# A change to a kernel

A Trainium2 kernel in raw Bass. Each change is traced through the code before it is run; then its result is given, and at the end why.

## The inputs

From the reference program:

~~~python
D_MODEL = 1024
BATCH = 1
SEQ = 256
DEPTH = 2
GRID_W = 64
CTX_LEN = 256
EPS = 1e-6
N_BRANCH = 4
BRANCH_W = 512
POOL_GROUPS = 4
POOL_GC = BRANCH_W // POOL_GROUPS
POOL_WINDOWS = (2, 4, 8, 16)
DIFF_HEADS = 4
DIFF_DH = 64
DIFF_DV = BRANCH_W // DIFF_HEADS
DIFF_QBLOCK = 128
ROPE_BASE = 10000.0
SGU_GROUPS = 4
SGU_GC = BRANCH_W // SGU_GROUPS
SGU_CHUNK = 128
NA_HEADS = 8
NA_DH = BRANCH_W // NA_HEADS
NA_WIN_R = 8
NA_WIN_C = 16
N_EXPERTS = 16
EC_CAPACITY = 2
D_EXPERT = 1024
COL_SIZES = (
    DIFF_HEADS * 2 * DIFF_DH,
    BRANCH_W,
    BRANCH_W,
    BRANCH_W,
    DIFF_HEADS * 2 * DIFF_DH,
    BRANCH_W,
    BRANCH_W,
    BRANCH_W,
    BRANCH_W,
    N_BRANCH * D_MODEL,
)
KV_COLS = sum(COL_SIZES[:4])
IN_COLS = sum(COL_SIZES)
kernel_name = "hybrid_gated_branch_dit_block"
_drawn_inputs = setup_inputs
def setup_inputs(seed: int = 0) -> dict:
    key = jax.random.key(seed)
    ks = jax.random.split(key, 24)
    nrm = lambda k, shape, s: jax.random.normal(k, shape, jnp.float32) * s
    D, L, E, F = D_MODEL, DEPTH, N_EXPERTS, D_EXPERT
    return {
        'x': nrm(ks[0], (BATCH, SEQ, D), 1.0),
        'c': nrm(ks[1], (BATCH, D), 1.0),
        'ctx': nrm(ks[2], (BATCH, CTX_LEN, D), 1.0),
        'c_ctx': nrm(ks[3], (D,), 1.0),
        'w_mod': nrm(ks[4], (L, D, 6 * D), 0.5 * D ** -0.5),
        'b_mod': nrm(ks[5], (L, 6 * D), 0.02),
        'norm1_g': 1.0 + nrm(ks[6], (L, D), 0.02),
        'norm2_g': 1.0 + nrm(ks[7], (L, D), 0.02),
        'w_in': nrm(ks[8], (L, D, IN_COLS), D ** -0.5),
        'pool_w': nrm(ks[9], (L, POOL_GROUPS, POOL_GC, POOL_GC), POOL_GC ** -0.5),
        'pool_scale': 1.0 + nrm(ks[10], (L, BRANCH_W), 0.1),
        'diff_lambda': nrm(ks[11], (L, 4, DIFF_DH), 0.1),
        'diff_subln_g': 1.0 + nrm(ks[12], (L, DIFF_DV), 0.02),
        'sgu_norm_g': 1.0 + nrm(ks[13], (L, BRANCH_W), 0.02),
        'sgu_w': nrm(ks[14], (L, SGU_GROUPS, SGU_CHUNK, SGU_CHUNK), SGU_CHUNK ** -0.5),
        'sgu_b': 1.0 + nrm(ks[15], (L, SGU_GROUPS, SGU_CHUNK), 0.1),
        'na_rpb': nrm(ks[16], (L, NA_HEADS, 2 * NA_WIN_R - 1, 2 * NA_WIN_C - 1), 0.1),
        'w_br': nrm(ks[17], (L, N_BRANCH, BRANCH_W, D), BRANCH_W ** -0.5),
        'w_out': nrm(ks[18], (L, D, D), D ** -0.5),
        'router_w': nrm(ks[19], (L, D, E), D ** -0.5),
        'moe_w1': nrm(ks[20], (L, E, D, F), D ** -0.5),
        'moe_w3': nrm(ks[21], (L, E, D, F), D ** -0.5),
        'moe_w2': nrm(ks[22], (L, E, F, D), F ** -0.5),
        'final_g': 1.0 + nrm(ks[23], (D,), 0.02),
    }
def setup_inputs(seed=0):
    import zlib
    import numpy as np
    out = dict(_drawn_inputs(seed))
    spreads = {}
    factors = {'norm1_g': 5.33,
     'norm2_g': 5.848,
     'diff_lambda': 3.451,
     'diff_subln_g': 8.0,
     'sgu_norm_g': 8.0,
     'sgu_b': 3.22,
     'na_rpb': 8.0,
     'final_g': 2.908}
    for name, (base, spread) in spreads.items():
        noise = np.random.default_rng([zlib.crc32(name.encode()), seed]).standard_normal(out[name].shape)
        drawn = base * np.exp(spread * noise) if base else spread * noise
        out[name] = __import__('jax').numpy.asarray(drawn.astype(out[name].dtype))
    for name, factor in factors.items():
        out[name] = (out[name] * factor).astype(out[name].dtype)
    return out
~~~

## The kernel

This version passes the check below. Parts that the changes do not touch are left out, as marked.

~~~python
import math
from contextlib import ExitStack
import numpy as np
import concourse.bass as bass
from concourse import mybir
D = 1024
T = 256
L = 2
GRID_W = 64
BW = 512
NBR = 4
E = 16
# ... lines 13 to 17 left out
KD = D // 128
NEG = -1.0e30
NSLOT = 6
ESLOT = 12
GROUPS = [("su", "f", 3584), ("sv", "t", 4096), ("pz", "f", 3072), ("dk", "f", 0), ("dv", "t", 512),
# ... lines 23 to 25 left out
NW = 4 * len(GROUPS)
NC_ALL = NW + NBR * KD + KD
MERGE_ORDER = (0, 2, 1, 3)
C_ID, C_FLIP, C_PERM = 0, 128, 256
C_COS, C_SIN = 384, 640
C_TRI, C_ONE = 896, 1024
C_IOTA, C_MASK = 1152, 1184
# ... lines 33 to 39 stand in the diff
S_ALL = 48
# ... lines 41 to 73 left out
        self.sem, self.per_layer = sem, per_layer
    def at(self, layer, count):
        return self.sem, sum(self.per_layer[:layer]) + count
# ... lines 77 to 88 left out
        units.append(dict(u, bank=4 + na % 4, order=na))
# ... lines 90 to 115 left out
    blocks = attention_blocks(l)
    nb = len(blocks)
# ... lines 118 to 128 left out
def mod_steps(l):
    first = [(l, q) for q in range(3 * KD, 5 * KD)] + ([(l + 1, q) for q in range(2 * KD)] if l + 1 < L else [])
    second = [(l, q) for q in range(2 * KD, 3 * KD)] + [(l, q) for q in range(5 * KD, 6 * KD)]
    return first, second
def merge_steps(l):
    first, second = mod_steps(l)
    half, slots = 2 * KD, attention_slots(l)
    steps, m = [], 0
    for n in range(NBR * KD):
# ... lines 138 to 143 left out
        u["mod"] = [(m_ + (0 if n < half else len(first)), todo[m_])
# ... lines 145 to 150 stand in the diff
    ALU = mybir.AluOpType
    AX = mybir.AxisListType
    ds = bass.ds
    ctx = ExitStack()
    with ctx:
        def sb(name, shape, dt=f32, where=ctx):
            return where.enter_context(nc.sbuf_tensor(name, shape, dt))
        def signal(name, *per_layer):
            return Signal(ctx.enter_context(nc.semaphore(name)), list(per_layer))
        def counter(name):
            return ctx.enter_context(nc.semaphore(name))
# ... lines 162 to 164 left out
        cst = sb("cst", [128, C_ALL])
        par = sb("par", [128, P_ALL])
# ... lines 167 to 169 left out
        work = sb("work", [128, 9, 512])
        small = sb("small", [128, 256])
        cond = sb("cond", [128, KD, 32])
# ... lines 173 to 179 stand in the diff
        msk = sb("msk", [128, 2, 2 * E])
        place = sb("place", [128, 2, 2, E])
        with ExitStack() as mixers:
            wr = sb("wr", [128, 2, 2, 1024], f32r, mixers)
            hTr = sb("hTr", [128, 2, KD, 2 * T], f32r, mixers)
# ... lines 185 to 187 left out
        PS = ctx.enter_context(nc.psum_tensor("PS", [128, 8, 512], f32))
        def unit_of(i, n=1):
            return arena[:, i:i + n, :].rearrange("p a b -> p (a b)")
# ... lines 191 to 193 left out
        branches = unit_of(0, 4).rearrange("p (i k t) -> p i k t", i=NBR, k=4)
        nab = nab_all[:, :].rearrange("p (h n) -> p h n", h=8)
        x_flat = x[:, :, :].rearrange("p a b -> p (a b)")
        mT = [x_flat[:, :].rearrange("p (k t) -> p k t", k=KD), x_flat[:, 2 * D:].rearrange("p (k t) -> p k t", k=KD)]
        g1b = unit_of(6).rearrange("p (a b) -> p a b", a=2)
        htmp = unit_of(6).rearrange("p (a b) -> p a b", a=4)
# ... lines 200 to 219 left out
        ss, ms, rstd = small[:, 0:4], small[:, 4:8], small[:, 8:12]
        half = small[:, 12:16]
        nmx = small[:, 16:20].rearrange("p (a b) -> p a b", a=2)
# ... lines 223 to 232 left out
        p_t = work[:, 0:4, :].rearrange("p (a b) c -> p a b c", a=2)
# ... lines 234 to 239 stand in the diff
        loaded = [counter(f"slot_loaded{i}") for i in range(NSLOT)]
# ... lines 241 to 243 left out
        x_loaded = counter("x_loaded")
# ... lines 245 to 249 left out
        MOD0 = 2 * KD
        MS = [MOD0 + sum(len(x_) for x_ in mod_steps(0)), sum(len(x_) for x_ in mod_steps(1))]
        mod_sum = signal("mod_sum", *MS)
# ... lines 253 to 265 stand in the diff
        tmp_dve = signal("tmp_dve", *[2 * n for _, _, n in norms[:4]])
        h_hi = signal("h_hi", *[4 * n for _, _, n in norms[:4]])
        h_lo = signal("h_lo", *[4 * n for _, _, n in norms[:4]])
        w_hi = signal("w_hi", NC_ALL, NC_ALL)
        w_lo = signal("w_lo", NC_ALL, NC_ALL)
        chunk_sum = signal("chunk_sum", NC_ALL, NC_ALL)
        rw_hi = signal("rw_hi", 1, 1)
# ... lines 273 to 277 left out
        dve_step = counter("dve_step")
# ... lines 279 to 288 left out
        BL = [attention_blocks(l) for l in range(L)]
        NB = [len(b) for b in BL]
        TU = [tr_units(l) for l in range(L)]
        scores = signal("scores", *NB)
        maxes = signal("maxes", *NB)
        exps = signal("exps", *NB)
        probs = signal("probs", *NB)
        tr_made = signal("tr_made", *[len(u) for u, _ in TU])
        at_act = signal("at_act", *[n["act"] for _, n in TU])
# ... lines 298 to 304 left out
        NM = NBR * KD
        projs = signal("projs", NM, NM)
        sigs = signal("sigs", NM, NM)
        gated = signal("gated", NM, NM)
        merged = signal("merged", NM, NM)
        m_hi = signal("m_hi", KD, KD)
# ... lines 311 to 317 stand in the diff
        aff_ready = signal("aff_ready", 1, 1)
# ... lines 319 to 351 left out
        def item(kind, l, idx, release):
            item_at[kind, l, idx] = (len(items) % NSLOT, len(items) // NSLOT)
            items.append((kind, l, idx, release))
# ... lines 355 to 369 stand in the diff
                if n < MOD0:
                    return 0, n
                n -= MOD0
# ... lines 373 to 378 stand in the diff
            n = {"act": 0, "dve": 0}
# ... lines 380 to 384 left out
        def _(sync):
# ... lines 386 to 390 left out
            def load_items(lo, hi):
                for n in range(lo, hi):
# ... lines 393 to 408 left out
                    elif idx < NW + NM:
# ... lines 410 to 412 left out
                        dst = dst.rearrange("p (k n) -> p k n", k=KD)
                    else:
                        src = w_out_v[l, idx - NW - NM]
                    sync.dma_start(dst, src).then_inc(loaded[n % NSLOT], 16)
# ... lines 417 to 425 stand in the diff
                at_item = end
# ... lines 427 to 446 left out
        def _(pe):
            def mm(o, a, b, first, last):
                return nc.tensor.matmul(o, a, b, start=first, stop=last)
            def take(key):
                slot, use = item_at[key]
                pe.wait_ge(loaded[slot], 16 * (use + 1))
                return ring[:, slot, :]
            def three(o, wh, wl, ah, al, first, last, weights_move):
                if weights_move:
                    mm(o, ah, wh, first, False)
                    mm(o, ah, wl, False, False)
                    return mm(o, al, wh, False, last)
                mm(o, wh, ah, first, False)
                mm(o, wh, al, False, False)
                return mm(o, wl, ah, False, last)
# ... lines 462 to 480 left out
                        i.then_inc(mod_cols.sem, 1)
# ... lines 482 to 494 stand in the diff
                        nc.tensor.matmul(o[32 * j:32 * j + 32, :], cond[:, k, :], w[:, k * 128:(k + 1) * 128],
                                         start=(kk == 0), stop=(kk == 1 and j > 0), tile_position=(0, 32 * j),
                                         skip_group_check=True)
# ... lines 498 to 505 stand in the diff
                            for j in range(2):
                                i = nc.tensor.transpose(PS[:, 4 * s + kp, kk * T + j * 128:kk * T + (j + 1) * 128],
                                                        xn[:, 2 * s + j, (2 * kp + kk) * 128:(2 * kp + kk + 1) * 128],
                                                        ident)
                        i.then_inc(xt_ready.sem, 1)
# ... lines 511 to 525 stand in the diff
                for u in units:
# ... lines 527 to 600 left out
                def values(b):
                    kind, s, qt, h = blocks[b]
                    nkt, m0 = (4, 0) if s == 0 else (2, 2)
                    g = b // 4
                    if b % 4 == 0 and g >= 1:
                        pe.wait_ge(*o_norm.at(l, g))
                    mine = [u for u in tr if u["kind"] == "p" and u["b"] == b]
                    for u in mine:
                        pe.wait_ge(*own(u, at_act, at_dve).at(l, u["nth"]))
                    for u in mine:
                        w = 128 // len(mine)
                        c = h * 128 + u["a"] * w
                        v = region["dv"] if kind == "diff" else region["nv"]
                        for kt in range(nkt):
                            i = mm(PS[:, 4, c:c + w], at[:, u["t"] % 2, kt * 128:(kt + 1) * 128],
                                   v[:, m0 + kt, c:c + w], kt == 0, kt == nkt - 1)
                    i.then_inc(pv.sem, 1)
# ... lines 618 to 623 left out
                    i.then_inc(tr_made.sem, 1)
# ... lines 625 to 635 stand in the diff
                done = MOD0 if l == 0 else 0
                open_mod = None
# ... lines 638 to 670 stand in the diff
                for s in range(7):
                    pe.sem_inc(e_freed[s], 1)
# ... lines 673 to 687 left out
                pe.wait_ge(*mix_sum.at(l, 2 * NT[l]))
                pe.sem_inc(chunk_sum.sem, 1)
# ... lines 690 to 707 stand in the diff
                                            aff[:, j, 0:NS, :].rearrange("p a b -> p (a b)"), ident)
# ... lines 709 to 785 left out
        def _(act):
# ... lines 787 to 790 left out
            def high(l, j):
                if j >= NC_ALL:
                    return
                slot, use = item_at["chunk", l, j]
                act.wait_ge(loaded[slot], 16 * (use + 1))
# ... lines 796 to 825 stand in the diff
                tok = NS * T
                if l:
                    act.wait_ge(*comb_x.at(l - 1, 2 * NT[l - 1] * NP[l - 1]))
# ... lines 829 to 838 stand in the diff
                n_aux = 0
# ... lines 840 to 918 left out
# ... lines 919 to 931 stand in the diff
                                act.wait_ge(*gate_bc.at(l, bc + 1))
                                dst = g1b[:, s, (q % KD) * 128:(q % KD + 1) * 128] if q // KD == 2 else \
# ... lines 934 to 936 left out
                for _, (ml, q) in MERGE[l][-1]["mod"]:
                    for s in range(streams(ml) if q // KD == 2 else 1):
                        act.wait_ge(*gate_bc.at(l, bc + 1))
                        dst = g1b[:, s, (q % KD) * 128:(q % KD + 1) * 128] if q // KD == 2 else \
                            g2r[:, (q % KD) * 128:(q % KD + 1) * 128]
                        nc.scalar.activation(dst, PS[:, bc % 2, 0:128], ACT.Copy).then_inc(gate_rows.sem, 1)
                        bc += 1
# ... lines 944 to 960 stand in the diff
# ... lines 961 to 978 left out
        def _(pool):
            steps = [0]
            def step(ins):
                steps[0] += 1
                ins.then_inc(pool_step, 1)
                pool.wait_ge(pool_step, steps[0])
# ... lines 985 to 993 left out
# ... lines 994 to 999 stand in the diff
            for l in range(L):
                NS = streams(l)
                tok = NS * T
# ... lines 1003 to 1010 stand in the diff
# ... lines 1011 to 1038 left out
                pool.tensor_tensor(tb, tb, cst[:, C_MASK:C_MASK + GRID_W].unsqueeze(1).broadcast_to([128, 48, GRID_W]),
                                   ALU.add).then_inc(bias_masked.sem, 1)
# ... lines 1041 to 1050 stand in the diff
            def step(ins):
                steps[0] += 1
                ins.then_inc(dve_step, 1)
                dve.wait_ge(dve_step, steps[0])
            def low(l, j):
                if j >= NC_ALL:
                    return
                slot, _ = item_at["chunk", l, j]
                dve.wait_ge(*w_hi.at(l, j + 1))
                nc.vector.tensor_tensor(wr[:, j % 2, 1, :], ring[:, slot, :], wr[:, j % 2, 0, :].bitcast(f32),
# ... lines 1061 to 1067 stand in the diff
                g0 = (S_N1 if norm == 0 else S_N2) + KD * ml
                step(nc.vector.tensor_scalar(modA[:, norm, :, :], cols[:, 1, :, :], 1.0, None, ALU.add))
# ... lines 1070 to 1114 stand in the diff
                step(nc.vector.tensor_tensor(lt, lp[:, :, 0, :], lp[:, :, 1, :], ALU.mult))
                nc.vector.reduce_sum(lam[:, 0:2], lt, axis=AX.X).then_inc(lam_prod.sem, 1)
# ... lines 1117 to 1124 left out
                for pos, u in enumerate(units):
# ... lines 1126 to 1180 left out
                    if u["kind"] == "w" and u["name"] == "pz" and u["ch"] == 3:
                        dve.wait_ge(*v_rstd.at(l, 1))
                        for m in range(2 * NS):
                            nc.vector.tensor_scalar(v_[:, m, :], v_[:, m, :], vmv[:, m, 0:1], vrstd[:, m:m + 1],
                                                    ALU.subtract, ALU.mult).then_inc(v_norm.sem, 1)
# ... lines 1186 to 1199 stand in the diff
                        nk = 2 * T if s == 0 else T
                        dve.wait_ge(*exps.at(l, b + 1))
                        if kind == "diff":
# ... lines 1203 to 1207 left out
                            nc.vector.scalar_tensor_tensor(out=p_t[:, b % 2, 0, 0:nk], in0=p_t[:, b % 2, 1, 0:nk],
                                                           scalar=r_[:, 1:2], in1=p_t[:, b % 2, 0, 0:nk],
                                                           op0=ALU.mult, op1=ALU.add).then_inc(probs.sem, 1)
# ... lines 1211 to 1216 stand in the diff
                        nkt = 4 if blocks[u["b"]][1] == 0 else 2
# ... lines 1218 to 1243 left out
                                .then_inc(o_norm.sem, 1)
# ... lines 1245 to 1294 stand in the diff
                                     negate=True).then_inc(r_max.sem, 1)
                dve.wait_ge(*r_exp.at(l, NT[l]))
                step(nc.vector.reciprocal(rinv[:, 0:NT[l]], rsum[:, 0:NT[l]]))
                for m in range(NT[l]):
                    ins = nc.vector.tensor_scalar(aff[:, m % 2, m // 2, :], rex[:, m, :], rinv[:, m:m + 1], None, ALU.mult)
# ... lines 1300 to 1377 left out
    par = np.zeros((L, 128, P_ALL), np.float32)
# ... lines 1379 to 1393 left out
    d.update(par=par, stay=stay, cst=shape_constants(), final_g=np.ascontiguousarray(wide(a["final_g"])))
# ... lines 1395 to 1406 left out
~~~

## The check

Each version is built for the chip and then run in the instruction-level simulator with its race detector on. The run must end, and the outputs must be finite and agree with the reference within bounds. A version can fail by a data race, a semaphore race, a deadlock, NaN or inf, wrong values, a read of memory that it has not written, or a refusal by the build. The simulator fills memory that was never written with NaN and refuses most reads of bytes that still belong to an earlier tile.

## Change 1, to the kernel above

~~~diff
--- before.py
+++ after.py
@@ -33,7 +33,8 @@
 C_SELC, C_SELR, C_SELY = 1248, 1250, 1506
 C_CNT = 1634
 C_ALL = C_CNT + 4 * 16
-P_POOLW, P_SGUW, P_SGUB, P_LAM, P_RW = 0, 512, 1024, 1536, 1792
+P_POOLW, P_SGUW, P_RW, P_SGUB, P_LAM = 0, 512, 1024, 1152, 1664
+RW_COLS = KD * E + 128 - E
 P_PSC, P_SUBG, P_SGUG = 1920, 1924, 1925
 P_ALL = 1929
 S_N1, S_N2, S_C = 0, 16, 32
@@ -145,6 +146,13 @@
                     for m_ in range(at_ * len(todo) // half, (at_ + 1) * len(todo) // half)]
         steps.append(u)
     return steps
+def unit_events(u):
+    events = [("gates", 0), ("gates", 1), ("proj", None)] + [("mod", m) for m in u["mod"]]
+    n, k, order = len(u["att"]), len(events), []
+    for i, e in enumerate(events):
+        order.append(e)
+        order += [("att", u["att"][j]) for j in range(n) if (j + 1) * k // n - 1 == i]
+    return order
 def build(nc, A, out):
     f32, f32r = mybir.dt.float32, mybir.dt.float32r
     ACT = mybir.ActivationFunctionType
@@ -173,7 +181,7 @@
         modp = sb("modp", [128, 2, 128])
         modA = sb("modA", [128, 2, 2, KD])
         modB = sb("modB", [128, 2, 2, KD])
-        rwr = sb("rwr", [128, 2, 128], f32r)
+        rwr = sb("rwr", [128, 2, RW_COLS], f32r)
         selp = sb("selp", [128, 256])
         rex = sb("rex", [128, 4, E])
         aff = sb("aff", [128, 2, 2, E])
@@ -234,6 +242,7 @@
         at = work[:, 4:6, :]
         on = work[:, 6, :]
         sgt = work[:, 7:9, :]
+        mix_tmp = lambda c: unit_of(7)[:, 1024 + 512 * (c % 2):1536 + 512 * (c % 2)]
         vtmp = work[:, 7:9, :]
         NT = [2 * streams(l) for l in range(L)]
         norms = [(0, 0, 2), (0, 1, streams(0)), (1, 0, 2), (1, 1, streams(1)), (2, 0, 1)]
@@ -253,13 +262,13 @@
         mod_part = signal("mod_part", *MS)
         mod_cols = signal("mod_cols", 3, 1)
         mod_ready = signal("mod_ready", 3, 1)
+        MODULATED = [(0, 1), (0, 2), (0, 3), (1, 1)]
         NGB = [KD * streams(l) + KD for l in range(L)]
         gate_bc = signal("gate_bc", *NGB)
         gate_rows = signal("gate_rows", *NGB)
         NN = [2 * n for _, _, n in norms]
         sq_done = signal("sq_done", *NN)
-        ms_done = signal("ms_done", *[1] * 5)
-        rstd_done = signal("rstd_done", *[1] * 5)
+        rstd_done = signal("rstd_done", *[n for _, _, n in norms])
         xn_ready = signal("xn_ready", *NN)
         xt_ready = signal("xt_ready", *[4 * n for _, _, n in norms[:4]])
         tmp_act = signal("tmp_act", *[2 * n for _, _, n in norms[:4]])
@@ -311,7 +320,10 @@
         m_lo = signal("m_lo", KD, KD)
         x_back = counter("x_back")
         mix_sum = signal("mix_sum", *[2 * n for n in NT])
+        mix_gated = signal("mix_gated", *[2 * n for n in NT])
         mix_x = signal("mix_x", *[2 * n for n in NT])
+        logitsT = signal("logitsT", 1, 1)
+        logits_copied = signal("logits_copied", 1, 1)
         logits = signal("logits", 1, 1)
         r_max = signal("r_max", 1, 1)
         r_exp = signal("r_exp", *NT)
@@ -355,15 +367,15 @@
         for n in range(MOD0):
             item("mod", 0, n, mod_sum.at(0, n + 1))
         for l in range(L):
-            for q in range(NW):
+            for q in range(NW + 2):
                 item("chunk", l, q, w_lo.at(l, q + 1))
             done = MOD0 if l == 0 else 0
             for u in MERGE[l]:
-                item("chunk", l, NW + u["n"], w_lo.at(l, NW + u["n"] + 1))
                 item("br", l, u["n"], projs.at(l, u["n"] + 1))
+                item("chunk", l, NW + u["n"] + 2, w_lo.at(l, NW + u["n"] + 3))
                 for m_, _ in u["mod"]:
                     item("mod", l, done + m_, mod_sum.at(l, done + m_ + 1))
-            for k in range(KD):
+            for k in range(2, KD):
                 item("chunk", l, NW + NM + k, w_lo.at(l, NW + NM + k + 1))
         def mod_of(l, n):
             if l == 0:
@@ -373,6 +385,8 @@
             first, second = mod_steps(l)
             return (first + second)[n]
         block = ctx.enter_context(nc.Block())
+        def mod_bank(l, n):
+            return 5 + n % 2 if l == 0 and n < MOD0 else 7
         def own(u, a, d):
             return a if u["by"] == "act" else d
         def last_of(units, name, kind):
@@ -417,9 +431,10 @@
             sync.dma_start(stay[:, :], A["stay"]).then_inc(consts_loaded, 16)
             sync.dma_start(cst[:, :], A["cst"]).then_inc(consts_loaded, 16)
             sync.dma_start(bm[:, :, :], A["b_mod"].rearrange("l (a b) -> a l b", b=128)).then_inc(consts_loaded, 16)
+            load_items(0, 4)
             sync.dma_start(x[:, 0:2, :], A["x"].rearrange("o (m p) d -> p (o m) d", p=128)).then_inc(x_loaded, 16)
             sync.dma_start(x[:, 2:4, :], A["ctx"].rearrange("o (m p) d -> p (o m) d", p=128)).then_inc(x_loaded, 16)
-            at_item = 0
+            at_item = 4
             for l in range(L):
                 end = max(n for n, it in enumerate(items) if it[1] == l) + 1
                 load_items(at_item, end)
@@ -482,13 +497,16 @@
             def mod_chunk(l, n):
                 ml, q = mod_of(l, n)
                 w = take(("mod", l, n))
-                if n:
+                start = l == 0 and n < MOD0
+                if start and n >= 2:
+                    pe.wait_ge(*mod_part.at(l, n - 1))
+                elif n and not start:
                     pe.wait_ge(*mod_part.at(l, n))
                 if l == 0 and n == MOD0:
                     pe.wait_ge(*mod_ready.at(0, 1))
                 if n == (MOD0 if l == 0 else 0) + len(mod_steps(l)[0]):
                     pe.wait_ge(*mod_ready.at(l, 3 if l == 0 else 1))
-                o = PS[:, 7, 0:128]
+                o = PS[:, mod_bank(l, n), 0:128]
                 for kk in range(2):
                     for j in range(4):
                         k = 4 * kk + j
@@ -498,8 +516,8 @@
                 nc.tensor.matmul(o[0:2, :], cst[0:48, C_ID + q:C_ID + q + 1].broadcast_to([48, 2]), bm[:, ml, :],
                                  start=False, stop=True, tile_position=(0, 0), skip_group_check=True)\
                     .then_inc(mod_sum.sem, 1)
-            def transposes(nn, n_streams):
-                for s in range(n_streams):
+            def transposes(nn, of_streams):
+                for s in of_streams:
                     pe.wait_ge(*xn_ready.at(nn, 2 * s + 2))
                     for kp in range(4):
                         for kk in range(2):
@@ -511,15 +529,17 @@
             pe.wait_ge(consts_loaded, 48)
             pe.wait_ge(cond_ready, 2)
             for n in range(MOD0):
+                mod_chunk(0, n)
                 if n:
                     mod_post(0, n - 1)
-                mod_chunk(0, n)
+                if n == MOD0 - 3:
+                    transposes(0, [0])
             mod_post(0, MOD0 - 1)
             pe.wait_ge(*mod_ready.at(0, 1))
             for l in range(L):
                 NS = streams(l)
                 tok = NS * T
-                transposes(2 * l, 2)
+                transposes(2 * l, [1] if l == 0 else [0, 1])
                 units, counts = WU[l]
                 pe.wait_ge(*h_lo.at(2 * l, 8))
                 seen = {"w": [], "aux": []}
@@ -625,11 +645,11 @@
                 def attention(slot):
                     if slot < nb:
                         score(slot)
+                    if 0 <= slot - 2 < nb:
+                        values(slot - 2)
                     for u in tr:
                         if u["slot"] == slot and u["kind"] == "p":
                             turn(u)
-                    if 0 <= slot - 2 < nb:
-                        values(slot - 2)
                     for u in tr:
                         if u["slot"] == slot and u["kind"] == "o":
                             turn_out(u)
@@ -638,33 +658,35 @@
                 pe.wait_ge(*pool_out.at(l, 4))
                 for u in MERGE[l]:
                     n, j, v = u["n"], NW + u["n"], u["v"]
-                    pe.wait_ge(*w_lo.at(l, j + 1))
-                    if n:
-                        pe.wait_ge(*sigs.at(l, n))
-                    for k in range(KD):
-                        i = three(PS[:, 5, 0:tok], wr[:, j % 2, 0, k * 128:(k + 1) * 128],
-                                  wr[:, j % 2, 1, k * 128:(k + 1) * 128], hTr[:, 0, k, 0:tok], hTr[:, 1, k, 0:tok],
-                                  k == 0, k == KD - 1, False)
-                    i.then_inc(chunk_sum.sem, 1)
-                    for slot in u["att"][0:1]:
-                        attention(slot)
-                    br = take(("br", l, n))
-                    if n:
-                        pe.wait_ge(*gated.at(l, n))
-                    if v == 0:
-                        if u["p"] >= 2:
-                            pe.wait_ge(*at_act.at(l, tr_n["act"]))
-                    for k in range(4):
-                        i = mm(PS[:, 6, 0:tok], br[:, k * 128:(k + 1) * 128],
-                               branches[:, MERGE_ORDER[u["p"]], k, 0:tok], k == 0, k == 3)
-                    i.then_inc(projs.sem, 1)
-                    for slot in u["att"][1:]:
-                        attention(slot)
-                    for m_, _ in u["mod"]:
-                        if open_mod is not None:
-                            mod_post(l, open_mod)
-                        mod_chunk(l, done + m_)
-                        open_mod = done + m_
+                    for what, arg in unit_events(u):
+                        if what == "gates":
+                            if arg == 0:
+                                pe.wait_ge(*w_lo.at(l, j + 1))
+                                if n:
+                                    pe.wait_ge(*sigs.at(l, n))
+                            for k in range(arg * KD // 2, (arg + 1) * KD // 2):
+                                i = three(PS[:, 5, 0:tok], wr[:, j % 2, 0, k * 128:(k + 1) * 128],
+                                          wr[:, j % 2, 1, k * 128:(k + 1) * 128], hTr[:, 0, k, 0:tok],
+                                          hTr[:, 1, k, 0:tok], k == 0, k == KD - 1, False)
+                            if arg == 1:
+                                i.then_inc(chunk_sum.sem, 1)
+                        elif what == "proj":
+                            br = take(("br", l, n))
+                            if n:
+                                pe.wait_ge(*gated.at(l, n))
+                            if v == 0 and u["p"] >= 2:
+                                pe.wait_ge(*at_act.at(l, tr_n["act"]))
+                            for k in range(4):
+                                i = mm(PS[:, 6, 0:tok], br[:, k * 128:(k + 1) * 128],
+                                       branches[:, MERGE_ORDER[u["p"]], k, 0:tok], k == 0, k == 3)
+                            i.then_inc(projs.sem, 1)
+                        elif what == "att":
+                            attention(arg)
+                        else:
+                            if open_mod is not None:
+                                mod_post(l, open_mod)
+                            open_mod = done + arg[0]
+                            mod_chunk(l, open_mod)
                 mod_post(l, open_mod)
                 pe.wait_ge(*projs.at(l, NM))
                 pe.wait_ge(*pv.at(l, nb))
@@ -690,18 +712,21 @@
                 for s in (7, 8):
                     pe.sem_inc(e_freed[s], 1)
                 pe.wait_ge(*mix_x.at(l, 2 * NT[l]))
-                transposes(2 * l + 1, NS)
+                transposes(2 * l + 1, range(NS))
                 pe.wait_ge(*h_lo.at(2 * l + 1, 4 * NS))
                 pe.wait_ge(*rw_lo.at(l, 1))
-                for m in range(NT[l]):
-                    for k in range(KD):
-                        i = three(PS[:, 0, m * E:(m + 1) * E], rwr[:, 0, k * E:(k + 1) * E], rwr[:, 1, k * E:(k + 1) * E],
-                                  hTr[:, 0, k, m * 128:(m + 1) * 128], hTr[:, 1, k, m * 128:(m + 1) * 128],
-                                  k == 0, k == KD - 1, True)
-                i.then_inc(logits.sem, 1)
-                pe.wait_ge(*logits.at(l, 1))
+                for k in range(KD):
+                    i = three(PS[:, 7, 0:tok], rwr[:, 0, k * E:k * E + 128], rwr[:, 1, k * E:k * E + 128],
+                              hTr[:, 0, k, 0:tok], hTr[:, 1, k, 0:tok], k == 0, k == KD - 1, False)
+                i.then_inc(logitsT.sem, 1)
+                pe.wait_ge(*logitsT.at(l, 1))
                 for s in (9, 10, 11):
                     pe.sem_inc(e_freed[s], 1)
+                pe.wait_ge(*logits_copied.at(l, 1))
+                for m in range(NT[l]):
+                    i = nc.tensor.transpose(PS[:, 0, m * E:(m + 1) * E], work[0:E, 8, m * 128:(m + 1) * 128],
+                                            cst[0:E, C_ID:C_ID + E])
+                i.then_inc(logits.sem, 1)
                 pe.wait_ge(*aff_ready.at(l, 1))
                 for j in range(2):
                     i = nc.tensor.transpose(PS[0:NS * E, 1, j * 128:(j + 1) * 128],
@@ -796,30 +821,39 @@
                 if j >= 2:
                     act.wait_ge(*chunk_sum.at(l, j - 1))
                 nc.scalar.activation(wr[:, j % 2, 0, :], ring[:, slot, :], ACT.Copy).then_inc(w_hi.sem, 1)
-            def squares(nn, n_streams):
+            def squares(nn, n_streams, written=None):
                 for m in range(2 * n_streams):
+                    if written is not None:
+                        act.wait_ge(*written.at(nn // 2, 2 * m + 2))
                     nc.scalar.activation(sq_junk, x[:, m, :], ACT.Square, accum_out=ss[:, m:m + 1])\
                         .then_inc(sq_done.sem, 1)
                     act.wait_ge(*sq_done.at(nn, m + 1))
             def modulate(nn, norm, n_streams):
-                for b in range(4 * n_streams):
+                act.wait_ge(*mod_ready.at(*MODULATED[nn]))
+                def part_high(b):
+                    if b % 2:
+                        act.wait_ge(*tmp_dve.at(nn, b // 2 + 1))
+                    else:
+                        act.wait_ge(*tmp_act.at(nn, b // 2 + 1))
                     s, kp = b // 4, b % 4
-                    if b % 2 == 0:
-                        act.wait_ge(*xt_ready.at(nn, b + 1))
-                        if b >= 4:
-                            act.wait_ge(*h_lo.at(nn, b - 3))
-                        for kk in range(2):
-                            k = 2 * kp + kk
-                            ins = nc.scalar.activation(htmp[:, b % 4, kk * T:(kk + 1) * T], PS[:, b, kk * T:(kk + 1) * T],
-                                                       ACT.Identity, bias=modB[:, norm, s, k:k + 1],
-                                                       scale=modA[:, norm, s, k:k + 1])
-                        ins.then_inc(tmp_act.sem, 1)
-                        act.wait_ge(*tmp_act.at(nn, b // 2 + 1))
-                    else:
-                        act.wait_ge(*tmp_dve.at(nn, b // 2 + 1))
                     nc.scalar.activation(hTr[:, 0, 2 * kp:2 * kp + 2, s * T:(s + 1) * T],
                                          htmp[:, b % 4, :].rearrange("p (k t) -> p k t", k=2), ACT.Copy)\
                         .then_inc(h_hi.sem, 1)
+                for b in range(0, 4 * n_streams, 2):
+                    s, kp = b // 4, b % 4
+                    act.wait_ge(*xt_ready.at(nn, b + 1))
+                    if b >= 4:
+                        act.wait_ge(*h_lo.at(nn, b - 3))
+                    for kk in range(2):
+                        k = 2 * kp + kk
+                        ins = nc.scalar.activation(htmp[:, b % 4, kk * T:(kk + 1) * T], PS[:, b, kk * T:(kk + 1) * T],
+                                                   ACT.Identity, bias=modB[:, norm, s, k:k + 1],
+                                                   scale=modA[:, norm, s, k:k + 1])
+                    ins.then_inc(tmp_act.sem, 1)
+                    if b:
+                        part_high(b - 1)
+                    part_high(b)
+                part_high(4 * n_streams - 1)
             act.wait_ge(x_loaded, 32)
             for l in range(L):
                 NS = streams(l)
@@ -829,10 +863,9 @@
                 squares(2 * l, 2)
                 high(l, 0)
                 high(l, 1)
-                act.wait_ge(*mod_ready.at(0, 1 if l == 0 else 3))
                 modulate(2 * l, 0, 2)
                 act.wait_ge(par_loaded, 16 * (l + 1))
-                nc.scalar.activation(rwr[:, 0, :], par[:, P_RW:P_RW + KD * E], ACT.Copy).then_inc(rw_hi.sem, 1)
+                nc.scalar.activation(rwr[:, 0, :], par[:, P_RW:P_RW + RW_COLS], ACT.Copy).then_inc(rw_hi.sem, 1)
                 act.wait_ge(*lam_prod.at(l, 1))
                 nc.scalar.activation(lam[:, 2:4], lam[:, 0:2], ACT.Exp).then_inc(lam_exp.sem, 1)
                 units, counts = WU[l]
@@ -919,13 +952,16 @@
                 bc = 0
                 for u in MERGE[l]:
                     n = u["n"]
-                    act.wait_ge(*chunk_sum.at(l, NW + n + 1))
-                    if n >= 2:
-                        act.wait_ge(*merged.at(l, n - 1))
-                    nc.scalar.activation(sgt[:, n % 2, 0:tok], PS[:, 5, 0:tok], ACT.Sigmoid).then_inc(sigs.sem, 1)
-                    for slot in u["att"]:
-                        attention(slot)
-                    high(l, NW + n + 2)
+                    for what, arg in unit_events(u):
+                        if what == "att":
+                            attention(arg)
+                        elif what == "gates" and arg == 1:
+                            act.wait_ge(*chunk_sum.at(l, NW + n + 1))
+                            if n >= 2:
+                                act.wait_ge(*merged.at(l, n - 1))
+                            nc.scalar.activation(sgt[:, n % 2, 0:tok], PS[:, 5, 0:tok], ACT.Tanh, scale=0.5)\
+                                .then_inc(sigs.sem, 1)
+                            high(l, NW + n + 2)
                     if n >= 2 * KD + 1:
                         for _, (ml, q) in MERGE[l][n - 1]["mod"]:
                             for s in range(streams(ml) if q // KD == 2 else 1):
@@ -944,17 +980,17 @@
                 for k in range(KD):
                     act.wait_ge(*merged.at(l, NM - KD + k + 1))
                     act.wait_ge(*chunk_sum.at(l, NW + NM))
-                    nc.scalar.activation(hTr[:, 0, k, 0:tok], mT[l][:, k, :], ACT.Copy).then_inc(m_hi.sem, 1)
+                    nc.scalar.activation(hTr[:, 0, k, 0:tok], mT[l][:, k, :], ACT.Copy, scale=0.5).then_inc(m_hi.sem, 1)
                 if l == 0:
                     act.wait_ge(*m_lo.at(l, KD))
                     act.dma_start(x[:, 0:2, :], A["x"].rearrange("o (m p) d -> p (o m) d", p=128)).then_inc(x_back, 16)
                     act.dma_start(x[:, 2:4, :], A["ctx"].rearrange("o (m p) d -> p (o m) d", p=128)).then_inc(x_back, 16)
                 for k in range(2, KD):
                     high(l, NW + NM + k)
-                act.wait_ge(*mix_x.at(l, 2 * NT[l]))
-                squares(2 * l + 1, NS)
-                act.wait_ge(*mod_ready.at(l, 2 if l == 0 else 1))
+                squares(2 * l + 1, NS, mix_x)
                 modulate(2 * l + 1, 1, NS)
+                act.wait_ge(*logitsT.at(l, 1))
+                nc.scalar.activation(work[0:E, 8, 0:tok], PS[0:E, 7, 0:tok], ACT.Copy).then_inc(logits_copied.sem, 1)
                 act.wait_ge(*r_max.at(l, 1))
                 for m in range(NT[l]):
                     nc.scalar.activation(rex[:, m, :], PS[:, 0, m * E:(m + 1) * E], ACT.Exp, bias=rmx[:, m:m + 1],
@@ -994,6 +1030,11 @@
             def inverse_root(sq, mean, root, n, scale, ready):
                 step(pool.tensor_scalar(mean[:, 0:n], sq, scale, EPS, ALU.mult, ALU.add))
                 pool.tensor_tensor(root[:, 0:n], mean[:, 0:n], half[:, 0:n], ALU.pow).then_inc(ready, 1)
+            def norm_roots(nn, n_streams):
+                for s in range(n_streams):
+                    pool.wait_ge(*sq_done.at(nn, 2 * s + 2))
+                    c = slice(2 * s, 2 * s + 2)
+                    inverse_root(ss[:, c], ms[:, c], rstd[:, c], 2, 1.0 / D, rstd_done.sem)
             pool.memset(cond[:, :, :], 0.0).then_inc(cond_ready, 1)
             pool.memset(half, -0.5).then_inc(half_ready, 1)
             pool.wait_ge(half_ready, 1)
@@ -1003,8 +1044,9 @@
                 if l:
                     pool.wait_ge(*logits.at(l - 1, 1))
                 pool.dma_start(par[:, :], A["par"][l]).then_inc(par_loaded, 16)
-                pool.wait_ge(*sq_done.at(2 * l, 4))
-                inverse_root(ss[:, 0:4], ms, rstd, 4, 1.0 / D, rstd_done.sem)
+                norm_roots(2 * l, 2)
+                if l == 0:
+                    pool.wait_ge(*mod_ready.at(0, 1))
                 load_bias(l)
                 pool.wait_ge(*v_stats.at(l, 1))
                 inverse_root(vmv[:, 0:2 * NS, 1], vms, vrstd, 2 * NS, 1.0, v_rstd.sem)
@@ -1041,10 +1083,8 @@
                 for g in range(NG[l] // 2):
                     pool.wait_ge(*o_ss.at(l, g + 1))
                     inverse_root(oss[:, 0:4], oms, orstd, 4, 1.0 / 128, o_rstd.sem)
-                pool.wait_ge(*sq_done.at(2 * l + 1, 2 * NS))
-                inverse_root(ss[:, 0:2 * NS], ms, rstd, 2 * NS, 1.0 / D, rstd_done.sem)
-            pool.wait_ge(*sq_done.at(4, 2))
-            inverse_root(ss[:, 0:2], ms, rstd, 2, 1.0 / D, rstd_done.sem)
+                norm_roots(2 * l + 1, NS)
+            norm_roots(4, 1)
         @block.vector
         def _(dve):
             steps = [0]
@@ -1061,7 +1101,7 @@
                                         ALU.subtract).then_inc(w_lo.sem, 1)
             def mod_out(l, n):
                 dve.wait_ge(*mod_sum.at(l, n + 1))
-                nc.vector.tensor_copy(modp[:, n % 2, :], PS[:, 7, 0:128]).then_inc(mod_part.sem, 1)
+                nc.vector.tensor_copy(modp[:, n % 2, :], PS[:, mod_bank(l, n), 0:128]).then_inc(mod_part.sem, 1)
             def mod_columns(l, ml, norm, sec):
                 dve.wait_ge(*mod_cols.at(l, sec))
                 cols = PS[:, 7, 256 + 32 * norm:288 + 32 * norm].rearrange("p (a k s) -> p a s k", a=2, s=2)
@@ -1070,45 +1110,55 @@
                 for s in range(2):
                     step(nc.vector.tensor_tensor(modA[:, norm, s, :], modA[:, norm, s, :], stay[:, g0:g0 + KD], ALU.mult))
                 nc.vector.tensor_copy(modB[:, norm, :, :], cols[:, 0, :, :]).then_inc(mod_ready.sem, 1)
-            def normalise(nn, n_streams):
-                dve.wait_ge(*rstd_done.at(nn, 1))
-                for m in range(2 * n_streams):
+            def normalise(nn, s):
+                dve.wait_ge(*rstd_done.at(nn, s + 1))
+                for m in range(2 * s, 2 * s + 2):
                     nc.vector.tensor_scalar(xn[:, m, :], x[:, m, :], rstd[:, m:m + 1], None, ALU.mult)\
                         .then_inc(xn_ready.sem, 1)
             def modulate(nn, norm, n_streams):
-                for b in range(4 * n_streams):
+                dve.wait_ge(*mod_ready.at(*MODULATED[nn]))
+                def part_low(b):
                     s, kp = b // 4, b % 4
-                    if b % 2:
-                        dve.wait_ge(*xt_ready.at(nn, b + 1))
-                        if b >= 4:
-                            dve.wait_ge(*h_lo.at(nn, b - 3))
-                        for kk in range(2):
-                            k = 2 * kp + kk
-                            ins = nc.vector.tensor_scalar(htmp[:, b % 4, kk * T:(kk + 1) * T], PS[:, b, kk * T:(kk + 1) * T],
-                                                          modA[:, norm, s, k:k + 1], modB[:, norm, s, k:k + 1],
-                                                          ALU.mult, ALU.add)
-                        ins.then_inc(tmp_dve.sem, 1)
-                        dve.wait_ge(*tmp_dve.at(nn, b // 2 + 1))
                     dve.wait_ge(*h_hi.at(nn, b + 1))
                     nc.vector.tensor_tensor(hTr[:, 1, 2 * kp:2 * kp + 2, s * T:(s + 1) * T],
                                             htmp[:, b % 4, :].rearrange("p (k t) -> p k t", k=2),
                                             hTr[:, 0, 2 * kp:2 * kp + 2, s * T:(s + 1) * T].bitcast(f32),
                                             ALU.subtract).then_inc(h_lo.sem, 1)
+                for b in range(1, 4 * n_streams, 2):
+                    s, kp = b // 4, b % 4
+                    dve.wait_ge(*xt_ready.at(nn, b + 1))
+                    if b >= 4:
+                        dve.wait_ge(*h_lo.at(nn, b - 3))
+                    for kk in range(2):
+                        k = 2 * kp + kk
+                        ins = nc.vector.tensor_scalar(htmp[:, b % 4, kk * T:(kk + 1) * T], PS[:, b, kk * T:(kk + 1) * T],
+                                                      modA[:, norm, s, k:k + 1], modB[:, norm, s, k:k + 1],
+                                                      ALU.mult, ALU.add)
+                    ins.then_inc(tmp_dve.sem, 1)
+                    if b > 1:
+                        part_low(b - 2)
+                    part_low(b - 1)
+                part_low(4 * n_streams - 1)
             dve.wait_ge(consts_loaded, 48)
             for n in range(MOD0):
                 mod_out(0, n)
+                if n == MOD0 - 4:
+                    dve.wait_ge(x_loaded, 32)
+                    normalise(0, 0)
+                    normalise(0, 1)
             mod_columns(0, 0, 0, 1)
-            dve.wait_ge(x_loaded, 32)
             for l in range(L):
                 NS = streams(l)
                 tok = NS * T
                 lam_init = 0.8 - 0.6 * math.exp(-0.3 * l)
-                normalise(2 * l, 2)
+                if l:
+                    normalise(2 * l, 0)
+                    normalise(2 * l, 1)
                 low(l, 0)
                 low(l, 1)
                 modulate(2 * l, 0, 2)
                 dve.wait_ge(*rw_hi.at(l, 1))
-                nc.vector.tensor_tensor(rwr[:, 1, :], par[:, P_RW:P_RW + KD * E], rwr[:, 0, :].bitcast(f32), ALU.subtract)\
+                nc.vector.tensor_tensor(rwr[:, 1, :], par[:, P_RW:P_RW + RW_COLS], rwr[:, 0, :].bitcast(f32), ALU.subtract)\
                     .then_inc(rw_lo.sem, 1)
                 lp = par[:, P_LAM:P_LAM + 256].rearrange("p (a b c) -> p a b c", a=2, b=2)
                 lt = modp[:, 0, :].rearrange("p (a c) -> p a c", a=2)
@@ -1186,14 +1236,6 @@
                 blocks, nb = BL[l], NB[l]
                 tr, tr_n = TU[l]
                 def attention(i_):
-                    if i_ < nb:
-                        s = blocks[i_][1]
-                        nk = 2 * T if s == 0 else T
-                        dve.wait_ge(*scores.at(l, i_ + 1))
-                        if i_ >= 2:
-                            dve.wait_ge(*exps.at(l, i_ - 1))
-                        nc.vector.reduce_max(nmx[:, i_ % 2, :], PS[:, 0:2, 0:nk], axis=AX.X,
-                                             negate=True).then_inc(maxes.sem, 1)
                     b = i_ - 1
                     if 0 <= b < nb:
                         kind, s, qt, h = blocks[b]
@@ -1211,6 +1253,14 @@
                         else:
                             nc.vector.reciprocal(nar[:, (b // 4) % 4, 2 * h:2 * h + 2], rs[:, b % 2, :])\
                                 .then_inc(probs.sem, 1)
+                    if i_ < nb:
+                        s = blocks[i_][1]
+                        nk = 2 * T if s == 0 else T
+                        dve.wait_ge(*scores.at(l, i_ + 1))
+                        if i_ >= 2:
+                            dve.wait_ge(*exps.at(l, i_ - 1))
+                        nc.vector.reduce_max(nmx[:, i_ % 2, :], PS[:, 0:2, 0:nk], axis=AX.X,
+                                             negate=True).then_inc(maxes.sem, 1)
                     for u in tr:
                         if u["slot"] != i_ or u["by"] != "dve":
                             continue
@@ -1245,50 +1295,57 @@
                 done = MOD0 if l == 0 else 0
                 for u in MERGE[l]:
                     n, v = u["n"], u["v"]
-                    for slot in u["att"][0:1]:
-                        attention(slot)
-                    dve.wait_ge(*sigs.at(l, n + 1))
-                    dve.wait_ge(*projs.at(l, n + 1))
-                    if u["p"] == 0:
-                        nc.vector.tensor_tensor(mT[l][:, v, :], sgt[:, n % 2, 0:tok], PS[:, 6, 0:tok], ALU.mult)\
-                            .then_inc(gated.sem, 1)
-                        dve.wait_ge(*gated.at(l, n + 1))
-                        dve.sem_inc(merged.sem, 1)
-                    else:
-                        nc.vector.tensor_tensor(sgt[:, n % 2, 0:tok], sgt[:, n % 2, 0:tok], PS[:, 6, 0:tok], ALU.mult)\
-                            .then_inc(gated.sem, 1)
-                        dve.wait_ge(*gated.at(l, n + 1))
-                        nc.vector.tensor_tensor(mT[l][:, v, :], mT[l][:, v, :], sgt[:, n % 2, 0:tok], ALU.add)\
-                            .then_inc(merged.sem, 1)
-                    for slot in u["att"][1:]:
-                        attention(slot)
-                    for m_, (ml, q) in u["mod"]:
-                        if m_ == len(mod_steps(l)[0]):
-                            mod_columns(l, l, 1, 3 if l == 0 else 1)
-                            if l + 1 < L:
-                                mod_columns(l, l + 1, 0, 3)
-                        mod_out(l, done + m_)
-                    low(l, NW + n + 2)
+                    for what, arg in unit_events(u):
+                        if what == "att":
+                            attention(arg)
+                        elif what == "proj":
+                            dve.wait_ge(*sigs.at(l, n + 1))
+                            dve.wait_ge(*projs.at(l, n + 1))
+                            first = u["p"] == 0
+                            dst = mT[l][:, v, :] if first else sgt[:, n % 2, 0:tok]
+                            nc.vector.scalar_tensor_tensor(out=dst, in0=sgt[:, n % 2, 0:tok], scalar=1.0,
+                                                           in1=PS[:, 6, 0:tok], op0=ALU.add, op1=ALU.mult)\
+                                .then_inc(gated.sem, 1)
+                            low(l, NW + n + 2)
+                            dve.wait_ge(*gated.at(l, n + 1))
+                            if first:
+                                dve.sem_inc(merged.sem, 1)
+                            else:
+                                nc.vector.tensor_tensor(mT[l][:, v, :], mT[l][:, v, :], dst, ALU.add)\
+                                    .then_inc(merged.sem, 1)
+                        elif what == "mod":
+                            m_ = arg[0]
+                            if m_ == len(mod_steps(l)[0]):
+                                mod_columns(l, l, 1, 3 if l == 0 else 1)
+                                if l + 1 < L:
+                                    mod_columns(l, l + 1, 0, 3)
+                            mod_out(l, done + m_)
                 for k in range(KD):
                     dve.wait_ge(*m_hi.at(l, k + 1))
-                    nc.vector.tensor_tensor(hTr[:, 1, k, 0:tok], mT[l][:, k, :], hTr[:, 0, k, 0:tok].bitcast(f32),
-                                            ALU.subtract).then_inc(m_lo.sem, 1)
+                    nc.vector.scalar_tensor_tensor(out=hTr[:, 1, k, 0:tok], in0=mT[l][:, k, :], scalar=0.5,
+                                                   in1=hTr[:, 0, k, 0:tok].bitcast(f32), op0=ALU.mult,
+                                                   op1=ALU.subtract).then_inc(m_lo.sem, 1)
                 for k in range(2, KD):
                     low(l, NW + NM + k)
                 dve.wait_ge(*gate_rows.at(l, NGB[l]))
                 if l == 0:
                     dve.wait_ge(x_back, 32)
+                def residual(c):
+                    m, h = c // 2, c % 2
+                    dve.wait_ge(*mix_gated.at(l, c + 1))
+                    xs_ = x[:, m, h * 512:(h + 1) * 512]
+                    nc.vector.tensor_tensor(xs_, xs_, mix_tmp(c), ALU.add).then_inc(mix_x.sem, 1)
                 for c in range(2 * NT[l]):
-                    m, h = c // 2, c % 2
                     dve.wait_ge(*mix_sum.at(l, c + 1))
-                    t_ = work[:, 7 + c % 2, :]
                     if c >= 2:
                         dve.wait_ge(*mix_x.at(l, c - 1))
-                    step(nc.vector.tensor_tensor(t_, PS[:, c, :], g1b[:, m // 2, h * 512:(h + 1) * 512], ALU.mult))
-                    nc.vector.tensor_tensor(x[:, m, h * 512:(h + 1) * 512], x[:, m, h * 512:(h + 1) * 512], t_, ALU.add)\
-                        .then_inc(mix_x.sem, 1)
-                dve.wait_ge(*mix_x.at(l, 2 * NT[l]))
-                normalise(2 * l + 1, NS)
+                    nc.vector.tensor_tensor(mix_tmp(c), PS[:, c, :], g1b[:, c // 4, (c % 2) * 512:(c % 2 + 1) * 512],
+                                            ALU.mult).then_inc(mix_gated.sem, 1)
+                    if c:
+                        residual(c - 1)
+                residual(2 * NT[l] - 1)
+                for s in range(NS):
+                    normalise(2 * l + 1, s)
                 modulate(2 * l + 1, 1, NS)
                 dve.wait_ge(*logits.at(l, 1))
                 nc.vector.reduce_max(rmx[:, 0:NT[l]], PS[:, 0, 0:NT[l] * E].rearrange("p (m e) -> p m e", e=E), axis=AX.X,
~~~

### Trace

1. Inventory, in diff order.
- `par` columns are reordered. `RW_COLS` = 128+128-16 = 240.
- `unit_events` is new.
- `rwr` grows to 240 columns.
- `mix_tmp` lies in arena unit 7, columns 1024 to 2047.
- `MODULATED` is added, `rstd_done` is counted per stream, and `mix_gated`, `logitsT` and `logits_copied` are added.
- Ring items are reordered. `mod_bank` gives banks 5 and 6 at the start. Four items load before `x`.
- PE: the start mod pipeline, split transposes, `values` before `turn`, event-driven merge, and transposed logits through bank 7.
- ACT: `squares` per tile, skewed modulate, Tanh, copy to `work[0:E, 8]`.
- Pool: `norm_roots`, and a wait before `load_bias`.
- DVE: skewed modulate, early normalise, probs before max, fused gate, pipelined residual.

2. Parameter layout. The fields are pool 0–511, sgu 512–1023, router 1024–1151, sgub 1152–1663 and lambda 1664–1919, with `P_PSC` at 1920: no overlap. The router read of 240 columns ends at 1263, inside the loaded sgub field. The host lines that fill `par` are left out. `rwr` grows by 2*112*4 = 896 bytes per partition, and the whole sum cannot be formed.

3. Does every chunk appear once in the item list? The first loop gives 0..NW+1, units 0..31 give NW+2..NW+33, and k = 2..7 gives NW+34..NW+39. That is all 40 after NW.
Can the ring of six stall? With two mods a unit, `br` n sits at relative 4n and the chunk at 4n+1. The chunk needs release of 4n-5, the second mod of unit n-2. The second mod, 4n+3, needs 4n-3, the chunk NW+n+1, released by `low` in unit n-1's proj event. With one mod a unit, the chunk 3n+1 needs 3n-5, unit n-2's chunk. All releases come from earlier units, so no cycle.

4. Start mod pipeline. n=0 uses bank 5 and n=1 bank 6. n=2 waits `mod_part.at(0, 1)`, so bank 5 has been read. n=15 waits 14, so n=13 has been read. Is `modp[:, n % 2]` overwritten too soon? `mod_out(n)` waits `mod_sum` n+1, and PE issued `mod_post(n-2)` before `mod_chunk(n)`. The Trainium skill's TensorE page says matmuls complete in program order, so the reader of that half is finished. At n=16 `start` is false and the wait is `mod_part` 16.

5. Early normalisation. DVE normalises after `mod_out(0, 12)`. PE runs chunk 13, then `mod_post(0, 12)`, then `transposes(0, [0])`, which waits `xn_ready` 2. ACT squares need only `x_loaded`, and Pool roots need only `sq_done`; Pool's new wait on `mod_ready` comes after `norm_roots`. DVE therefore gets `rstd_done` 1 and 2. Stream 0 uses banks 0–3, clear of 5, 6 and 7. Stream 1 uses banks 4–7 and runs after `pe.wait_ge(*mod_ready.at(0, 1))`, which follows all DVE reads of 5, 6 and 7.

6. Skewed modulate, eight parts.
- ACT: tmp0, high0; tmp2, high1, high2; tmp4 after `h_lo` 1, high3, high4; tmp6 after 3, high5, high6; high7.
- DVE: tmp1, low0; tmp3, low1, low2; tmp5 after `h_lo` 2, low3, low4; tmp7 after 4, low5, low6; low7.
Each `h_lo` threshold has been issued before its wait, and `h_hi` rises in part order. tmp4 reuses `htmp` 0 only once low0 has finished. With four parts the tail is high3 and low3. `MODULATED` resolves to 1, 2, 3 and 4, matching the order of the `mod_columns` calls.

7. Merge events. PE, ACT and DVE walk one list. A unit with n attention slots and k events drops a slot only if n > k. k is at least 3, and five where a unit has two mods; the slot assignment is left out. Bank 5 may stay open while attention runs; the printed attention banks are 0–1 and 4. The transpose banks are left out.
PE gates of unit n+1 wait `w_lo` NW+n+2, made by `low` in unit n-1. ACT's `high(l, NW + n + 2)` follows `chunk_sum` NW+n+1. Bank 6 is protected by `gated`, bank 5 by `sigs`, and `sgt` by `merged`.

8. Could the wait for `at_act` in unit 16 come before an attention slot? A lone slot now falls after the last event, thus after proj. This would hang only if unit 16 owned a slot. `half = 2 * KD` suggests the slots end at unit 15, but the assignment is left out.

9. Attention reorder. At slot s PE now runs `values(s-2)` before the turns of slot s. `values` needs the copies of block s-2. DVE forms probs of block s-1 in slot s, so a turn at block+1 is consistent: the needed turn was issued in slot s-1. Were turns at block+2 this would hang; the unit builder is left out.
At b=4, `values` also waits for `o_norm` of the first group, whose last values ran one slot earlier. DVE's place for it is left out as well, so a cycle through DVE's copy of slot s stays open. DVE putting probs before max adds no cycle: probs(i-1) needs `exps` i, which scores(i) do not feed.

10. Gate arithmetic. (tanh(g/2)+1)*proj is twice the sigmoid product. ACT's `scale=0.5` and DVE's `scalar=0.5` restore it in both halves of the split. `scalar_tensor_tensor` has one PSUM input and an SBUF output, which is legal. The add waits `gated`.

11. Residual. c=0 writes tmp0. c=1 writes tmp1, then residual 0. c=2 waits `mix_x` 1, writes tmp0, then residual 1. c=7 waits 6, and residual 7 closes. `g1b[:, c // 4]` equals the old m//2. Squares of tile m wait `mix_x` 2m+2, so both halves of x are present. Is unit 7's upper half free? Its aliases, `g2r` among them, are on lines left out. `g2r` is 1024 wide, which would fit the lower half.

12. Logits. The stationary slice at k=7 spans 112..239, within 240. Rows 0–15 of the output are the real logits; the other rows hold finite leftovers nobody reads. Bank 7 was freed by `h_lo` 4*NS. ACT copies it into `work[0:E, 8]`, and PE waits `logits_copied` before the transposes. Each takes [16,128] with a 16 by 16 identity to [128,16] in bank 0, the layout `reduce_max` reads. The hTr slots are freed after `logitsT`, the last reader. `rwr` and `par` turn over after `logits` of the old layer.

13. Roots per stream. `rstd_done` counts 2,2,2,1,1 match the five `norm_roots` calls, and `normalise(nn, s)` waits s+1. Pool writes columns 2:4 while DVE reads 0:2, which are disjoint.

14. Weighing. No printed line gives a race, a short count or an illegal operand. The open places are the slot of the turns and of `o_norm` against `values` (a hang) and the aliases of unit 7. DVE's probs-first order fits turns at block+1. The riskiest new access is the start mod's use of bank 5 or 6, closed by `pe.wait_ge(*mod_part.at(l, n - 1))` and, for the transposes, by the wait on `mod_ready`. A pass is the forecast, with a hang as the chief alternative.

Verdict before the run: it passes the check (chance of passing: 77 in 100).

### Result

The version passed the check.

## Why change 1 passed

A near version failed with a data race:

~~~text
RaceCondition: Single-core race (core 0)
READ(modB) without proper synchronization with prior op WRITE(modB) which is DVE instruction #24, but this READ is only synchronized with DVE instructions through #23.
Prior Instruction I-10353 : DVE TensorCopy wait:S[dve_step]>=3 out=[dt.float32@modB_set:[[32, 128], [1, 16]]] in=[dt.float32@PS_set+3840:[[4096, 128], [1, 2], [2, 8]]]  update:S[mod_ready]++1
[cut]
~~~

From that version to this one:

~~~diff
--- before.py
+++ after.py
@@ -263,4 +263,5 @@
         mod_cols = signal("mod_cols", 3, 1)
         mod_ready = signal("mod_ready", 3, 1)
+        MODULATED = [(0, 1), (0, 2), (0, 3), (1, 1)]
         NGB = [KD * streams(l) + KD for l in range(L)]
         gate_bc = signal("gate_bc", *NGB)
@@ -829,4 +830,5 @@
                     act.wait_ge(*sq_done.at(nn, m + 1))
             def modulate(nn, norm, n_streams):
+                act.wait_ge(*mod_ready.at(*MODULATED[nn]))
                 def part_high(b):
                     if b % 2:
@@ -862,5 +864,4 @@
                 high(l, 0)
                 high(l, 1)
-                act.wait_ge(*mod_ready.at(0, 1 if l == 0 else 3))
                 modulate(2 * l, 0, 2)
                 act.wait_ge(par_loaded, 16 * (l + 1))
@@ -988,5 +989,4 @@
                     high(l, NW + NM + k)
                 squares(2 * l + 1, NS, mix_x)
-                act.wait_ge(*mod_ready.at(l, 2 if l == 0 else 1))
                 modulate(2 * l + 1, 1, NS)
                 act.wait_ge(*logitsT.at(l, 1))
@@ -1117,4 +1117,5 @@
                         .then_inc(xn_ready.sem, 1)
             def modulate(nn, norm, n_streams):
+                dve.wait_ge(*mod_ready.at(*MODULATED[nn]))
                 def part_low(b):
                     s, kp = b // 4, b % 4
~~~

The easiest place to break is DVE's first `modulate`, which reads `modA` and `modB` that DVE itself wrote in `mod_columns(0, 0, 0, 1)`. In the kernel before the change, PE waited `mod_ready.at(0, 1)` before `transposes(2 * l, 2)`, so DVE's wait on `xt_ready` carried that write's completion. The change runs `transposes(0, [0])` inside the start loop, ahead of that wait, and moves `normalise(0, 0)` and `normalise(0, 1)` before `mod_columns`. The stream 0 counts of `xt_ready` then say nothing about `modB`. Now `dve.wait_ge(*mod_ready.at(*MODULATED[nn]))` orders it directly, with `(0, 1)` for the first norm.

The near version lacked only that DVE wait; its ACT waits merely stood outside `modulate`. Its message names I-10353, a TensorCopy into `modB` waiting `dve_step` >= 3 and incrementing `mod_ready`. Three steps match the first `mod_columns`. The cut message does not print the reader; it is likely DVE's `tensor_scalar` with `modB` as scalar operand, since ACT waited in both versions.

The deciding rule is the message's: a read must be synchronised with the prior write. The Trainium skill's VectorE page agrees that DRAIN does not make a same-engine read-after-write safe. It also says one intervening DVE op removed the measured staleness, and two `low` ops stood between here; harm on a chip is not run.

The trace in hindsight. The forecast was right. Step 5 proved the early transposes safe for the banks, and step 6 resolved `MODULATED` to 1, 2, 3 and 4, which is correct. Neither asked what the moved transposes had ordered for DVE's own `modB` read, so the pass was reached without its most fragile point; step 14 named the start banks as riskiest instead. Steps 8 and 9 (slot assignment, turns, place of `o_norm`), the transpose banks of step 7 and the unit 7 aliases of step 11 rested on left-out lines. The result settles them in the simulator: no hang and no overlap.

To carry over. When a producer such as PE's transposes is moved ahead of a semaphore wait, list every consumer that relied on its signal to carry that wait. Include the engine that wrote the data itself, since the VectorE page gives no same-engine read-after-write guarantee.
